# A change to a kernel

A Trainium2 kernel in Tile for eight cores. Each change is traced through the code before it is run; then its result is given, and at the end why.

## The inputs

From the reference program:

~~~python
D_MODEL = 1024
BATCH = 1
SEQ = 256
DEPTH = 2
N_EVEN = (DEPTH + 1) // 2
N_ODD = DEPTH // 2
EPS = 1e-6
CHUNK = 128
A_WIDTH = D_MODEL // 2
A_HEADS = 8
A_HEAD_DIM = A_WIDTH // A_HEADS
B_WIDTH = D_MODEL // 2
POOL_WINDOWS = (2, 4, 8, 16)
B_GROUPS = len(POOL_WINDOWS)
B_GROUP_DIM = B_WIDTH // B_GROUPS
IN_E = 2 * A_WIDTH + B_WIDTH
MIX_E = A_WIDTH + B_WIDTH
C_WIDTH = D_MODEL
CONV_K = 31
D_FF_DENSE = 2816
N_EXPERTS = 8
TOP_K = 2
D_FF_EXPERT = 3584
kernel_name = "hybrid_gmlp_pool_conformer_moe_trunk"
_drawn_inputs = setup_float32
def setup_float32(seed: int = 0) -> dict:
    key = jax.random.key(0)
    ks = iter(jax.random.split(key, 40))
    f32 = jnp.float32
    def nrm(shape, fan_in):
        return jax.random.normal(next(ks), shape, f32) * (fan_in ** -0.5)
    def gain(shape):
        return 1.0 + 0.05 * jax.random.normal(next(ks), shape, f32)
    def bias(shape):
        return 0.02 * jax.random.normal(next(ks), shape, f32)
    tri = jnp.tril(jnp.ones((CHUNK, CHUNK), f32))
    return {
        "x": jax.random.normal(next(ks), (BATCH, SEQ, D_MODEL), f32),
        "norm_mix_e": gain((N_EVEN, D_MODEL)),
        "w_in_e": nrm((N_EVEN, D_MODEL, IN_E), D_MODEL),
        "sgu_norm": gain((N_EVEN, A_WIDTH)),
        "w_spatial": nrm((N_EVEN, A_HEADS, CHUNK, CHUNK), CHUNK) * tri,
        "b_spatial": gain((N_EVEN, A_HEADS, CHUNK)),
        "w_pool": nrm((N_EVEN, B_GROUPS, B_GROUP_DIM, B_GROUP_DIM), B_GROUP_DIM),
        "pool_scale": gain((N_EVEN, B_WIDTH)),
        "w_out_e": nrm((N_EVEN, MIX_E, D_MODEL), MIX_E),
        "norm_ffn_e": gain((N_EVEN, D_MODEL)),
        "w_gate_d": nrm((N_EVEN, D_MODEL, D_FF_DENSE), D_MODEL),
        "w_up_d": nrm((N_EVEN, D_MODEL, D_FF_DENSE), D_MODEL),
        "w_down_d": nrm((N_EVEN, D_FF_DENSE, D_MODEL), D_FF_DENSE),
        "norm_mix_o": gain((N_ODD, D_MODEL)),
        "w_pw1": nrm((N_ODD, D_MODEL, 2 * C_WIDTH), D_MODEL),
        "b_pw1": bias((N_ODD, 2 * C_WIDTH)),
        "w_dw": nrm((N_ODD, CONV_K, C_WIDTH), CONV_K),
        "b_dw": bias((N_ODD, C_WIDTH)),
        "ln_g": gain((N_ODD, C_WIDTH)),
        "ln_b": bias((N_ODD, C_WIDTH)),
        "w_pw2": nrm((N_ODD, C_WIDTH, D_MODEL), C_WIDTH),
        "b_pw2": bias((N_ODD, D_MODEL)),
        "norm_ffn_o": gain((N_ODD, D_MODEL)),
        "w_router": nrm((N_ODD, D_MODEL, N_EXPERTS), D_MODEL),
        "w_gate_x": nrm((N_ODD, N_EXPERTS, D_MODEL, D_FF_EXPERT), D_MODEL),
        "w_up_x": nrm((N_ODD, N_EXPERTS, D_MODEL, D_FF_EXPERT), D_MODEL),
        "w_down_x": nrm((N_ODD, N_EXPERTS, D_FF_EXPERT, D_MODEL), D_FF_EXPERT),
        "norm_final": gain((D_MODEL,)),
    }
def setup_float32(seed=0):
    import zlib
    import numpy as np
    out = dict(_drawn_inputs(seed))
    spreads = {}
    factors = {'sgu_norm': 2.767, 'ln_b': 4.752, 'b_pw2': 4.061}
    for name, (base, spread) in spreads.items():
        noise = np.random.default_rng([zlib.crc32(name.encode()), seed]).standard_normal(out[name].shape)
        drawn = base * np.exp(spread * noise) if base else spread * noise
        out[name] = __import__('jax').numpy.asarray(drawn.astype(out[name].dtype))
    for name, factor in factors.items():
        out[name] = (out[name] * factor).astype(out[name].dtype)
    return out
def setup_inputs():
    return {k: jnp.asarray(v).astype(jnp.bfloat16) for k, v in setup_float32(0).items()}
~~~

## The kernel

This version passes the check below. Parts that the changes do not touch are left out, as marked.

~~~python
import numpy as np
from concourse import mybir
import concourse.bass as bass
BF = mybir.dt.bfloat16
F32 = mybir.dt.float32
I32 = mybir.dt.int32
FH = mybir.dt.float16
ALU = mybir.AluOpType
ACT = mybir.ActivationFunctionType
AX = mybir.AxisListType
ALL8 = ("core_a", "core_b", "hbm")
GROUPS = [list(range(8))]
EPS = 1e-6
WINDOWS = (2, 4, 8, 16)
def input_shard_spec():
    return {
        "sgu_norm": (None, ALL8),
        "w_spatial": (None, ALL8, None, None),
        "b_spatial": (None, ALL8, None),
        "w_out_e": (None, None, ALL8),
        "w_gate_d": (None, None, ALL8),
        "w_up_d": (None, None, ALL8),
# ... lines 23 to 34 left out
def _tables():
# ... lines 36 to 45 left out
    for r in range(8):
        hot[r, :, r] = 1.0
    return tab, hot.reshape(8 * 128, 8)
def kernel(tc, ins, outs):
    nc = tc.nc
# ... lines 51 to 55 left out
    pools = [
        tc.sbuf_pool(name="sb", bufs=1),
        tc.sbuf_pool(name="wring", bufs=13),
        tc.psum_pool(name="ps", bufs=5),
        tc.psum_pool(name="pt", bufs=2),
        tc.psum_pool(name="pw", bufs=1),
    ]
    sb, ring, psp, ptp, pwp = [p.__enter__() for p in pools]
    BIG = {"junk", "junkD", "ovf", "xg2", "ys2", "esel", "xt", "xT", "ev1", "ev2", "yp", "rsb", "ev4", "ev5", "ht", "yo", "rsx", "fr", "ot"}
    TMP = {"junk3", "sl3", "atT", "G2", "Gw2", "St2", "rsB2", "tg3", "at3", "xm2", "rsB", "tgs", "tvs", "rB1D", "rB2D", "rBlD", "mrBD", "h2b", "h2bg", "xsg", "rB1", "rB2", "rBl", "mrB", "hs1", "hs2", "t1_0", "t1_1", "t1_2", "t2", "tg", "tv", "th1", "xc", "mu", "mu2", "var", "rsl", "xm", "h3q", "h4", "h4q"}
    def S(shape, dt, name):
        if name in BIG:
            return sb.tile(shape, dt, name=name, tag="big", bufs=7)
        if name in TMP:
            return sb.tile(shape, dt, name=name, tag="tmp", bufs=9)
        return sb.tile(shape, dt, name=name)
    def PS(name="ps"):
        return psp.tile([128, 512], F32, name="ps")
    def PT(dt=BF):
        return ptp.tile([128, 1024], dt, name="pt")
    sync, act, pool, dve, pe = nc.sync, nc.scalar, nc.gpsimd, nc.vector, nc.tensor
    CAP = 96
    CW = (768, 256)
    OFF = (0, 768)
    PER = (5, 16)
# ... lines 81 to 98 left out
    wps = pwp.tile([128, 512], F32, name="wps")
    pend = [None]
    def mm(*a, **k):
        pend[0] = pe.matmul(*a, **k)
        return pend[0]
    def warm(n):
        with tc.issue_after(pend[0].ins):
            for _ in range(n):
                pe.matmul(wps[:], wz[:, 0:128], wz[:], start=True, stop=True)
    for _ in range(6):
        mm(wps[:], wz[:, 0:128], wz[:], start=True, stop=True)
    pio = PS()
    mm(pio[:, 0:128], ones[:], tri, start=True, stop=True)
    iota = S([128, 128], FH, "iota")
    iota = iota[:]
    x = ins["x"]
    rowA = S([32, 128], BF, "rowA")
    dve.memset(rowA[:], 0.0)
    rows = S([128, 128], BF, "rows")
    dve.memset(rows[:], 0.0)
    R = {}
    rpos = 0
    def addrows(name, ap, n, q=None):
        nonlocal rpos
        (q or sync).dma_start(out=rows[rpos:rpos + n, :], in_=ap if isinstance(ap, bass.AP) else ap[:])
        R[name] = rpos
        rpos += n
    rowG = S([8, 128], BF, "rowG")
    xt = S([128, 2, 1024], BF, "xt")
    sync.dma_start(out=xt[:, 0, :], in_=x[0, 0:128, :])
    act.dma_start(out=rowG[:], in_=ins["norm_mix_e"][0].rearrange("(k p) -> k p", p=128))
    act.dma_start(out=xt[:, 1, :], in_=x[0, 128:256, :])
    win = S([128, 8, 192], BF, "win")
    wsrc = ins["w_in_e"][0].rearrange("(k p) n -> p k n", p=128)
    for i, q in ((1, act), (0, sync), (2, sync)):
        q.dma_start(out=win[:, :, i * 64:(i + 1) * 64], in_=wsrc[:, :, bass.ds(pid * 64 + 512 * i, 64)])
    sync.dma_start(out=rowA[8:9, :], in_=ins["b_spatial"][0])
    sync.dma_start(out=rowA[9:13, :], in_=ins["pool_scale"][0].rearrange("(k p) -> k p", p=128))
    sync.dma_start(out=rowA[13:14, :], in_=ins["norm_ffn_e"][:, bass.ds(pid * 128, 128)])
    cst = S([128, 384], FH, "cst")
    sync.dma_start(out=cst[:], in_=tab[bass.ds(pid * 128, 128), :])
    m00, m01, m11 = cst[:, 0:128], cst[:, 128:256], cst[:, 256:384]
    wsp = S([128, 128], BF, "wsp")
    sync.dma_start(out=wsp[:], in_=ins["w_spatial"][0, 0])
    gB = S([128, 64], BF, "gB")
    sync.dma_start(out=gB[:], in_=ins["sgu_norm"][0, :].partition_broadcast(128))
    wpl = S([128, 4, 128], BF, "wpl")
    sync.dma_start(out=wpl[:], in_=ins["w_pool"][0].rearrange("g c d -> (g c) d").rearrange("(p j) d -> p j d", j=4))
    wob = S([128, 4, 128], BF, "wob")
    wo = ins["w_out_e"][0]
    woA = S([128, 8, 128], FH, "woA")
    woa = S([64, 8, 128], BF, "woa")
    sync.dma_start(out=woa[:], in_=wo[0:512, :].rearrange("(r p) n -> p r n", p=64))
    xs = S([128, 2, 128], BF, "xs")
    wgu = [ring.tile([128, 8, 352], BF, name="wblk") for _ in range(2)]
    def ld(out_, in_):
        return lambda: sync.dma_start(out=out_, in_=in_)
    rl = []
    def lrow(name, ap, n):
        nonlocal rpos
        rl.append(ld(rows[rpos:rpos + n, :], ap if isinstance(ap, bass.AP) else ap[:]))
        R[name] = rpos
        rpos += n
    rpos = 0
    lrow("gmown", ins["norm_mix_o"][:, bass.ds(pid * 128, 128)], 1)
    lrow("b1", ins["b_pw1"][0].rearrange("(h n) -> h n", h=2)[:, bass.ds(pid * 128, 128)], 2)
    lrow("wdw", ins["w_dw"][0], 31)
    lrow("gfown", ins["norm_ffn_o"][:, bass.ds(pid * 128, 128)], 1)
    lrow("bdw", ins["b_dw"], 1)
    lrow("lng", ins["ln_g"], 1)
    lrow("lnb", ins["ln_b"], 1)
    lrow("bp2", ins["b_pw2"], 1)
    pool.tensor_copy(xs[:], xt[:, :, bass.ds(pid * 128, 128)])
    lvG = []
    def vecs(src, n, name, ptr=None):
        ptr = ptr if ptr is not None else PT()
        pend[0] = pe.transpose(ptr[:, 0:n], src[0:n, :], ident[0:n, 0:n])
        v = S([128, n], F32, name)
        lvG.append(dve.tensor_copy(v[:], ptr[:, 0:n]))
        return v
    todo = []
    dsrcs = [ins[n][0].rearrange("(k p) n -> p k n", p=128) for n in ("w_gate_d", "w_up_d")]
    def gu(i, k0, k1):
        return ld(wgu[i][:, k0:k1], dsrcs[i][:, k0:k1])
    gu(0, 0, 2)()
    gu(0, 2, 4)()
    gu(0, 4, 6)()
    todo += [ld(wob[:], wo[512:1024, :].rearrange("(g p) n -> p g n", p=128)),
             gu(0, 6, 8), gu(1, 0, 4), gu(1, 4, 8)]
    gsrc = ins["w_gate_x"][0, 0].rearrange("(k p) f -> p k f", p=128)
    usrc = ins["w_up_x"][0, 0].rearrange("(k p) f -> p k f", p=128)
    dsrc = ins["w_down_x"][0, 0].rearrange("(k p) d -> p k d", p=128)
    gblk, ublk = [], []
    def xload(kind, f, k0, n):
        def go():
            lst = gblk if kind == "g" else ublk
            if k0 == 0:
                lst.append(ring.tile([128, 8, 512], BF, name="wblk"))
            src = gsrc if kind == "g" else usrc
            return sync.dma_start(out=lst[f][:, k0:k0 + n, :], in_=src[:, k0:k0 + n, f * 512:(f + 1) * 512])
        return go
    dblk = ([], [])
    def dload(h, k0, n):
        def go():
            if k0 % PER[h] == 0:
                dblk[h].append(ring.tile([128, PER[h], CW[h]], BF, name="wblk"))
            k = k0 % PER[h]
            return sync.dma_start(out=dblk[h][k0 // PER[h]][:, k:k + n, :], in_=dsrc[:, k0:k0 + n, OFF[h]:OFF[h] + CW[h]])
        return go
    atoms = [(kk, f, k) for f in range(5) for kk in ("g", "u") for k in range(8)]
    xq = [xload(kk, f, k0, 4) for f in (5, 6) for kk in ("g", "u") for k0 in (0, 4)]
    for t in range(0, 25, 5):
        xq += [dload(0, t, 3), dload(0, t + 3, 2)]
    xq += [dload(0, 25, 3), dload(1, 0, 8), dload(1, 8, 8), dload(1, 16, 8), dload(1, 24, 2), dload(1, 26, 2)]
    def release(fns, gate):
        for fn in fns:
            d = fn()
            tc.add_manual_dep(d.ins, gate.ins.name, mybir.DependencyInfo(mybir.DependencyClass.Sync, mybir.DependencyReason.DATA), reason="pace")
    def bulk(n, gate):
        take = atoms[:n]
        del atoms[:n]
        while take:
            kk, f, k = take.pop(0)
            m = 1
            if take and take[0] == (kk, f, k + 1):
                take.pop(0)
                m = 2
            release([xload(kk, f, k, m)], gate)
    lastq = [None]
    def rsq(v, name, fill=()):
        y, ya, yy, t, q, o = [S([128, 2], F32, name + k) for k in ("y", "a", "s", "t", "q", "o")]
        fill = list(fill)
        def step(fn):
            if fill:
                g = fill.pop(0)()
                with tc.issue_after(g.ins):
                    i = fn()
                for nx in fill[:1]:
                    fill[0] = lambda nx=nx, i=i: after(i, nx)
                return i
            return fn()
        def after(i, nx):
            with tc.issue_after(i.ins):
                return nx()
        step(lambda: dve.tensor_scalar(y[:].bitcast(I32), v[:].bitcast(I32), -0.5, 1597063007.0, ALU.mult, ALU.add))
        step(lambda: dve.tensor_tensor(yy[:], y[:], y[:], ALU.mult))
        dve.tensor_scalar(ya[:], y[:], 0.43356223, None, ALU.mult)
        step(lambda: dve.tensor_tensor(t[:], yy[:], v[:], ALU.mult))
        step(lambda: dve.scalar_tensor_tensor(q[:], t[:], -3.14774150, t[:], ALU.add, ALU.mult))
        lastq[0] = dve.scalar_tensor_tensor(o[:], q[:], 4.45423322, ya[:], ALU.add, ALU.mult)
        return o
    def rs_of(ss, name, scale, fill=()):
        v = S([128, 2], F32, name + "v")
        dve.tensor_scalar(v[:], ss, scale, EPS, ALU.mult, ALU.add)
        return rsq(v, name, fill)
    def bcast(col, name, pout=None, off=0):
        D = S([128, 2, 128], FH, name + "D")
        for c in range(2):
            dve.tensor_scalar(D[:, c, :], ident, col[:, c:c + 1], None, ALU.mult)
        p = pout if pout is not None else PS()
        for c in range(2):
            mm(p[:, off + c * 128:off + (c + 1) * 128], onesH[:], D[:, c, :], start=True, stop=True)
        return p
    svall = S([128, 8, 2], F32, "svall")
    ev1 = S([128, 8, 256], FH, "ev1")
    ev2 = S([128, 8, 256], FH, "ev2")
    sa1 = S([128, 8, 2], F32, "sa1")
    ccm = tc.collective(replica_groups=GROUPS, shared_outs=[svall[:], ev1[:], ev2[:], sa1[:]], sems=4)
    cc = ccm.__enter__()
    xT = S([128, 8, 256], FH, "xT")
    xevs = []
    px = [PT(), PT()]
    for c in range(2):
        if c == 1:
            with tc.issue_after(pend[0].ins):
                vG = vecs(rowG, 8, "vG", psp.tile([128, 1024], BF, name="ps"))
        for k in range(8):
            pend[0] = pe.transpose(px[k // 4][:, (k % 4) * 256 + c * 128:(k % 4) * 256 + (c + 1) * 128], xt[:, c, k * 128:(k + 1) * 128], ident)
    xdve = []
    for kk in range(8):
        src, gk = px[kk // 4][:, (kk % 4) * 256:(kk % 4 + 1) * 256], vG[:, kk:kk + 1]
        if kk < 4:
            xdve.append(lambda kk=kk, src=src, gk=gk: dve.tensor_scalar(xT[:, kk, :], src, gk, None, ALU.mult))
        else:
            xevs.append(lambda kk=kk, src=src, gk=gk: act.activation(xT[:, kk, :], src, ACT.Copy, scale=gk))
    ssx = S([128, 2], F32, "ssx")
    junk = S([128, 1024], BF, "junk")
    junkD = S([128, 1024], BF, "junkD")
    junk2 = S([128, 128], BF, "junk2")
    lsq = act.activation(junk[:], xt[:, 0, :], ACT.Square, scale=1.0 / 32.0, accum_out=ssx[:, 0:1])
    lsd = dve.scalar_tensor_tensor(junkD[:], xt[:, 1, :], 1.0 / 1024.0, xt[:, 1, :], ALU.mult, ALU.mult, accum_out=ssx[:, 1:2])
    with tc.issue_after(lsq.ins):
        for go in xevs:
            go()
    with tc.issue_after(lvG[0].ins):
        rs0 = rs_of(ssx[:], "rs0", 1.0, xdve)
    lastq0 = lastq[0]
    identH = S([128, 128], FH, "identH")
    with tc.issue_after(lastq0.ins):
        dve.tensor_copy(identH[:], ident)
        dve.tensor_copy(iota, pio[:, 0:128])
    identH = identH[:]
    uv = S([128, 2, 128], F32, "uv")
    z = S([128, 2, 64], FH, "z")
    ssv = S([128, 2], F32, "ssv")
    pin = [PS(), PS()]
    for n, k in enumerate((0, 4, 1, 5, 2, 6, 3, 7)):
        for c in range(2):
            mm(pin[c][:, 0:128], xT[:, k, c * 128:(c + 1) * 128], win[:, k, 0:128], start=(n == 0), stop=(n == 7))
    pz = PS()
    for c in range(2):
        for k in range(8):
            lpin = mm(pz[:, c * 64:(c + 1) * 64], xT[:, k, c * 128:(c + 1) * 128], win[:, k, 128:192], start=(k == 0), stop=(k == 7))
    for c in range(2):
        lgelu = act.activation(uv[:, c, :], pin[c][:, 0:128], ACT.Gelu_apprx_tanh, scale=rs0[:, c:c + 1])
        last_ssv = dve.scalar_tensor_tensor(junk2[:, c * 64:(c + 1) * 64], uv[:, c, 64:128], 1.0 / 512.0, uv[:, c, 64:128], ALU.mult, ALU.mult, accum_out=ssv[:, c:c + 1])
    with tc.issue_after(last_ssv.ins):
# ... lines 316 to 319 left out
    def gather(k, dst, src):
        i = cc.remote_dma_broadcast_einops(dst, src, remote_sem=cc.sems[k], repeat="R p f -> S p R f")
        cc.wait_inc(cc.sems[k], i, acquire=[dst])
# ... lines 323 to 346 left out
    with tc.issue_after(lgelu.ins):
        act.copy(wplT[:].rearrange("p g (i j) -> p j g i", j=4), ptr[:, 0:512].rearrange("p (j g i) -> p j g i", j=4, g=4))
        for g in range(4):
            act.activation(wobs[:, g, :], wob[:, g, :], ACT.Copy, scale=vA[:, 9 + g:10 + g])
    warm(8)
    def fold():
        for half in range(2):
            p = PS()
            for j in range(4):
                r = half * 4 + j
                g, h = r // 2, r % 2
                mm(p[64:128, j * 128:(j + 1) * 128], wplT[:, g, h * 64:(h + 1) * 64], wobs[:, g, :], start=True, stop=True)
            lwo = act.copy(woA[64:128, half * 4:half * 4 + 4, :].rearrange("p r n -> p (r n)"), p[64:128, :])
        with tc.issue_after(lwo.ins):
            act.activation(prime[:, 1:2], uv[0:1, 1, 0:1], ACT.Silu)
# ... lines 362 to 364 left out
    tc.add_manual_dep(lwa.ins, lsvs.ins.name, mybir.DependencyInfo(mybir.DependencyClass.Sync, mybir.DependencyReason.DATA), reason="pace")
# ... lines 366 to 390 left out
    wd = ring.tile([128, 3, 1024], BF, name="wblk")
# ... lines 392 to 412 left out
    def own_ss(src, name):
        q = S([128, 256], BF, "hs" + name)
        act.activation(q[:], src, ACT.Square)
        pl = PS()
        for c in range(2):
            mm(pl[:, c:c + 1], q[:, c * 128:(c + 1) * 128], ones[:, 0:1], start=True, stop=True)
        ss = S([128, 2], F32, "ss" + name)
        return ss, act.copy(ss[:], pl[:, 0:2])
    ss1, g2 = own_ss(h1[:], "1")
    i1 = cc.remote_dma_broadcast_einops(ev2[:], hb1[:], remote_sem=cc.sems[2], repeat="R p f -> S p R f")
# ... lines 423 to 437 left out
    def rstd_small(sa, name):
        st = S([128, 2], F32, name + "t")
        first = dve.tensor_reduce(st[:], sa[:].rearrange("p r c -> p c r"), axis=AX.X, op=ALU.add)
        return rs_of(st[:], name + "r", 1.0 / 1024.0), first
    def V(name, k=0):
        i = R[name] + k
        return vec[:, i:i + 1]
    actT = S([128, 3, 256], FH, "actT")
    rs1, first1 = rstd_small(sa1, "rB1")
    rB1 = S([128, 256], F32, "rB1")
    for f in range(3):
        fs = 128 if f < 2 else 96
        p = PS()
        for part in range(2):
# ... lines 452 to 454 left out
            if f == 0 and part == 0:
# ... lines 456 to 463 left out
                for k in range(15):
                    dg = pool.tensor_scalar(diag[:, k, :], ident, hbd[:, k:k + 1], None, ALU.mult)
                    if k == 0:
                        tc.add_manual_dep(dg.ins, first1.ins.name, mybir.DependencyInfo(mybir.DependencyClass.Sync, mybir.DependencyReason.DATA), reason="pace")
            if f == 1 and part == 0:
                with tc.issue_after(pend[0].ins):
                    pb1 = bcast(rs1, "rB1")
                act.copy(rB1[:], pb1[:, 0:256])
                fl0()
        def fl(f=f, p=p, fs=fs):
            t1 = S([128, 256], F32, f"t1_{f}")
            dve.tensor_tensor(t1[0:fs], p[0:fs, 0:256], rB1[0:fs], ALU.mult)
            s1 = S([128, 256], FH, f"s1_{f}")
            act.activation(s1[0:fs], t1[0:fs], ACT.Silu)
            dve.tensor_tensor(actT[0:fs, f, :], p[0:fs, 256:512], s1[0:fs], ALU.mult)
# ... lines 479 to 488 left out
    for d2 in range(4):
        if d2 % 2 == 0:
            g3d = dve.tensor_copy(yp[:, d2 * 2:d2 * 2 + 2, :].rearrange("p a t -> p (a t)"), pd[d2][:])
        else:
            g3 = act.copy(yp[:, d2 * 2:d2 * 2 + 2, :].rearrange("p a t -> p (a t)"), pd[d2][:])
    rsb = S([128, 8, 256], FH, "rsb")
    ev4 = S([128, 8, 256], FH, "ev4")
# ... lines 496 to 539 left out
    tvs = S([128, 256], F32, "tvs")
    act.copy(tgs[:], pga[:, 0:256])
    act.copy(tvs[:], pva[:, 0:256])
    dve.tensor_tensor(tg[:], tgs[:], rB2, ALU.mult)
    th = S([128, 256], FH, "th")
# ... lines 545 to 625 left out
    with tc.issue_after(pend[0].ins):
        for c in range(2):
            pend[0] = pe.transpose(ptr[:, c * 128:(c + 1) * 128], hb3[:, c * 128:(c + 1) * 128], identH)
    g7 = act.copy(payl[:], pl[:, 0:16].rearrange("p (c e) -> p c e", c=2))
    with tc.issue_after(g7.ins):
        act.activation(h3q[:], h3[:], ACT.Square)
# ... lines 632 to 636 left out
    dve.tensor_copy(pay[:].rearrange("p c d -> p (c d)"), ptr[:, 0:256])
    act.copy(past[:], pl2[:, 0:2])
    i1 = cc.remote_dma_broadcast_einops(lgr[:].rearrange("p r c e -> p r (c e)"), payl[:].rearrange("p c e -> p (c e)"), remote_sem=cc.sems[2], repeat="R p f -> S p R f")
    i2 = cc.remote_dma_broadcast_einops(ht[:].rearrange("p r c d -> p r (c d)"), pay[:].rearrange("p c d -> p (c d)"), remote_sem=cc.sems[3], repeat="R p f -> S p R f")
# ... lines 641 to 646 left out
    bulk(len(atoms), g7)
    release(xq, g7)
    L = S([128, 2, 8], F32, "L")
    dve.tensor_reduce(L[:], lgr[:].rearrange("p r c e -> p c e r"), axis=AX.X, op=ALU.add)
# ... lines 651 to 671 left out
    G = S([128, 2, CAP], FH, "G")
# ... lines 673 to 675 left out
    for r4 in range(4):
        p = PS()
        for j in range(2):
            r = r4 * 2 + j
            for c in range(2):
                mm(p[:, j * CAP:(j + 1) * CAP], ht[:, r, c, :], G[:, c, :], start=(c == 0), stop=(c == 1))
        dst = xg[:, r4 * 2:r4 * 2 + 2, :].rearrange("p r s -> p (r s)")
        if r4 % 2 == 0:
            lxg = dve.tensor_copy(dst, p[:, 0:2 * CAP])
        else:
            act.copy(dst, p[:, 0:2 * CAP])
    dve.tensor_copy(cnt[:], pq[0:1, 4:5])
    with tc.issue_after(lxg.ins):
        ss3 = S([128, 2], F32, "ss3")
        dve.tensor_reduce(ss3[:], str_[:].rearrange("p r c -> p c r"), axis=AX.X, op=ALU.add)
        rs3 = rs_of(ss3[:], "rs3", 1.0 / 1024.0)
        rsw = S([128, 2, 128], FH, "rsw")
        for c in range(2):
            lrw = dve.tensor_scalar(rsw[:, c, :], onesH[:], rs3[:, c:c + 1], None, ALU.mult)
    rsB = S([128, 2, CAP], F32, "rsB")
    aT = S([128, 28, CAP], FH, "aT")
    for f in range(7):
        for i2 in range(2):
            p = PS()
            if f == 0 and i2 == 0:
                for k in range(8):
                    for j in range(2):
                        for part, blk in ((0, gblk[f]), (1, ublk[f])):
                            o = part * 2 * CAP + j * CAP
                            mm(p[:, o:o + CAP], blk[:, k, j * 128:(j + 1) * 128], xg[:, k, :], start=(k == 0 and j == 0 and part == 0), stop=(k == 7), skip_group_check=True)
            for j in range(2 if f or i2 else 0):
                for part, blk in ((0, gblk[f]), (1, ublk[f])):
                    o = part * 2 * CAP + j * CAP
                    for k in range(8):
                        fo = (i2 * 2 + j) * 128
                        mm(p[:, o:o + CAP], blk[:, k, fo:fo + 128], xg[:, k, :], start=(k == 0), stop=(k == 7))
            if f == 0 and i2 == 1:
                with tc.issue_after(pend[0].ins):
                    prs = PS()
                    for c in range(2):
                        mm(prs[:, 0:CAP], rsw[:, c, :], G[:, c, :], start=(c == 0), stop=(c == 1))
                dve.tensor_copy(rsB[:, 0, :], prs[:, 0:CAP])
                lrB = dve.tensor_copy(rsB[:, 1, :], prs[:, 0:CAP])
            def gate(p=p):
                sl2 = sb.tile([128, 2 * CAP], FH, name="sl2", bufs=3)
                tg2 = sb.tile([128, 2 * CAP], F32, name="tg2", bufs=3)
                dve.tensor_tensor(tg2[:], p[:, 0:2 * CAP], rsB[:].rearrange("p a s -> p (a s)"), ALU.mult)
                act.activation(sl2[:], tg2[:], ACT.Silu)
                return sl2
            def up(sl2, ft, p=p):
                dve.tensor_tensor(aT[:, ft:ft + 2, :].rearrange("p a t -> p (a t)"), p[:, 2 * CAP:4 * CAP], sl2[:], ALU.mult)
            ft = f * 4 + i2 * 2
            if ft == 0:
                gate0, up0 = gate, up
                continue
            if ft == 2:
                up0(gate0(), 0)
            sl2 = gate()
            if f == 0 and i2 == 1:
                gat = tc.issue_after(lrB.ins)
                gat.__enter__()
                dve.tensor_tensor(is1[:], le[:], m8[:, :, 0], ALU.is_ge)
                dl = S([128, 2], F32, "dl")
                dve.tensor_tensor(dl[:], m8[:, :, 0], m8[:, :, 1], ALU.subtract)
                dve.tensor_tensor(dl[:], dl[:], rs3[:], ALU.mult)
                tht = S([128, 2], F32, "tht")
                act.activation(tht[:], dl[:], ACT.Tanh, scale=0.5)
                gt = S([128, 2], F32, "gt")
                dve.tensor_scalar(gt[:], tht[:], -0.5, 0.5, ALU.mult, ALU.add)
                dve.tensor_tensor(gt[:], gt[:], msk[:], ALU.mult)
                dve.tensor_tensor(is1[:], is1[:], tht[:], ALU.mult)
                dve.tensor_tensor(gt[:], gt[:], is1[:], ALU.add)
                dve.tensor_tensor(gt[:], gt[:], rs3[:], ALU.mult)
                Gw = S([128, 2, CAP], FH, "Gw")
                for c in range(2):
                    dve.tensor_scalar(Gw[:, c, :], iota[:, 0:CAP], pos[:, c:c + 1], gt[:, c:c + 1], ALU.is_equal, ALU.mult)
                St = S([CAP, 256], FH, "St")
                ptr = PT(FH)
                for c in range(2):
                    pe.transpose(ptr[0:CAP, c * 128:(c + 1) * 128], Gw[:, c, :], identH)
                dve.tensor_copy(St[:], ptr[0:CAP, 0:256])
                h3b = S([128, 256], FH, "h3b")
                dve.tensor_copy(h3b[:], h3[:])
                esel = S([128, 8, 128], FH, "esel")
                for r in range(8):
                    ei = pool.tensor_scalar(esel[:, r, :], ident, hotT[:, r:r + 1], None, ALU.mult)
                    if r == 0:
                        tc.add_manual_dep(ei.ins, lrB.ins.name, mybir.DependencyInfo(mybir.DependencyClass.Sync, mybir.DependencyReason.DATA), reason="pace")
                gat.__exit__(None, None, None)
                ovf = S([128, 2, 1024], FH, "ovf")
                zo = pool.memset(ovf[:], 0.0)
                tc.add_manual_dep(zo.ins, lrB.ins.name, mybir.DependencyInfo(mybir.DependencyClass.Sync, mybir.DependencyReason.DATA), reason="pace")
                nv = nc.values_load(cnt[:], min_val=0, max_val=256)
            up(sl2, ft)
    def resid(h):
        if h == 0:
            b = [PS(), PS(), PS()]
            ch = [(0, 0, 512, b[0][:], True), (1, 0, 512, b[1][:], False), (0, 512, 256, b[2][:, 0:256], True), (1, 512, 256, b[2][:, 256:512], True)]
        else:
            ch = [(c, 0, 256, PS()[:, 0:256], c == 0) for c in range(2)]
        for n, (c, o, w, acc, viadve) in enumerate(ch):
            e = (OFF[h] + o) // 128
            mm(acc, h3b[:, c * 128:(c + 1) * 128], esel[:, e:e + w // 128, :].rearrange("p r d -> p (r d)"), start=(n != 3), stop=False, skip_group_check=True)
            if not viadve:
                mm(acc, identH, ovf[:, c, OFF[h] + o:OFF[h] + o + w], start=False, stop=False, skip_group_check=True)
        return ch
    def tail(h, ysb, ch):
        dw = CW[h] // 8
        for c, o, w, acc, viadve in ch:
            mm(acc, St[:, c * 128:(c + 1) * 128], ysb[:, o:o + w], start=False, stop=True, skip_group_check=True)
        for c, o, w, acc, viadve in ch:
            done = 0
            while done < w:
                col = o + done
                r, d0 = col // dw, col % dw
                if d0 or w - done < dw:
                    n = min(dw - d0, w - done)
                    dst, src = yo[h][:, r, c, d0:d0 + n], acc[:, done:done + n]
                    add = ovf[:, c, OFF[h] + col:OFF[h] + col + n]
                else:
                    m = (w - done) // dw
                    n = m * dw
                    dst = yo[h][:, r:r + m, c, :]
                    src = acc[:, done:done + n].rearrange("p (r d) -> p r d", d=dw)
                    add = ovf[:, c, OFF[h] + col:OFF[h] + col + n].rearrange("p (r d) -> p r d", d=dw)
                if viadve:
                    lev = dve.tensor_tensor(dst, src, add, ALU.add)
                else:
                    leva = act.copy(dst, src)
                done += n
        i = cc.remote_dma_broadcast_einops(rsx[h].rearrange("p r c d -> p r (c d)"), yo[h].rearrange("p r c d -> p r (c d)"), remote_sem=cc.sems[h], rearrange="R p S f -> S p R f")
        cc.wait_inc(cc.sems[h], i, acquire=[rsx[h].rearrange("p r c d -> p r (c d)")])
        return lev, leva
    junk3 = S([128, 256], BF, "junk3")
    def tail2(h):
        dw = CW[h] // 8
        p = PS()
        for r in range(8):
            mm(p[:, 0:2 * dw], ident, rsx[h][:, r].rearrange("p c d -> p (c d)"), start=(r == 0), stop=(r == 7))
        for c in range(2):
            act.activation(junk3[:, c * dw:(c + 1) * dw], p[:, c * dw:(c + 1) * dw], ACT.Square, accum_out=fst[:, h * 2 + c:h * 2 + c + 1])
        g = gfB[:, 0:96] if h == 0 else gfB[:, 96:128]
        for c in range(2):
            dve.tensor_tensor(fpay[h][:, c, :], p[:, c * dw:(c + 1) * dw], g, ALU.mult)
        if h == 1:
            ist = cc.remote_dma_broadcast_einops(fsr[:], fst[:], remote_sem=cc.sems[4], repeat="R p f -> S p R f")
        i = cc.remote_dma_broadcast_einops(fr[h].rearrange("p r c d -> p r (c d)"), fpay[h][:].rearrange("p c d -> p (c d)"), remote_sem=cc.sems[2 + h], repeat="R p f -> S p R f")
        if h == 1:
            cc.wait_inc(cc.sems[4], ist, acquire=[fsr[:]])
        return i
    ya = [PS(), PS()]
    for ft in range(28):
        for dt in range(6):
            mm(ya[dt // 3][:, (dt % 3) * CAP:(dt % 3 + 1) * CAP], dblk[0][ft // 5][:, ft % 5, dt * 128:(dt + 1) * 128], aT[:, ft, :], start=(ft == 0 and dt % 3 == 0), stop=(ft == 27), skip_group_check=True)
    def parts(name):
        t = S([128, 2048], FH, name)
        return [t[:, OFF[h] * 2:(OFF[h] + CW[h]) * 2].rearrange("p (r c d) -> p r c d", r=8, c=2) for h in range(2)]
    rsx, fr, yo = parts("rsx"), parts("fr"), parts("yo")
    fsr = S([128, 8, 4], F32, "fsr")
    fpay = [S([128, 2, CW[h] // 8], FH, f"fpay{h}") for h in range(2)]
    fst = S([128, 4], F32, "fst")
    ccm = tc.collective(replica_groups=GROUPS, shared_outs=[rsx[0], rsx[1], fr[0], fr[1], fsr[:]], sems=5)
    cc = ccm.__enter__()
    C2 = 80
    po2 = S([128, 2], F32, "po2")
    G2 = S([128, 2, C2], FH, "G2")
    Gw2 = S([128, 2, C2], FH, "Gw2")
    xg2 = S([128, 8, C2], FH, "xg2")
    rs2 = S([C2, 1], F32, "rs2")
    St2 = S([C2, 256], FH, "St2")
    sl3 = S([C2, 512], FH, "sl3")
    at3 = S([C2, 512], FH, "at3")
    atT = S([128, 4, C2], FH, "atT")
    ys2 = S([C2, 1024], FH, "ys2")
    w2 = [ring.tile([128, 8, 512], BF, name="wblk") for _ in range(3)]
    with tc.If(nv > CAP):
        dve.tensor_scalar(po2[:], pos[:], -float(CAP), None, ALU.add)
        with tc.For_i(0, 2, 1):
            for c in range(2):
                dve.tensor_scalar(G2[:, c, :], iota[:, 0:C2], po2[:, c:c + 1], msk[:, c:c + 1], ALU.is_equal, ALU.mult)
                dve.tensor_scalar(Gw2[:, c, :], iota[:, 0:C2], po2[:, c:c + 1], gt[:, c:c + 1], ALU.is_equal, ALU.mult)
            for half in range(2):
                p = PS()
                for j in range(4):
                    for c in range(2):
                        mm(p[:, j * C2:(j + 1) * C2], ht[:, half * 4 + j, c, :], G2[:, c, :], start=(c == 0), stop=(c == 1))
                dve.tensor_copy(xg2[:, half * 4:half * 4 + 4, :].rearrange("p r s -> p (r s)"), p[:, 0:4 * C2])
            p = PS()
            for c in range(2):
                mm(p[0:C2, 0:1], G2[:, c, :], rsw[:, c, 0:1], start=(c == 0), stop=(c == 1))
            dve.tensor_copy(rs2[:], p[0:C2, 0:1])
            ptr = PT(FH)
            for c in range(2):
                pe.transpose(ptr[0:C2, c * 128:(c + 1) * 128], Gw2[:, c, :], identH)
            dve.tensor_copy(St2[:], ptr[0:C2, 0:256])
            y0, y1 = PS(), PS()
            for yy in (y0, y1):
                mm(yy[0:C2], wz[:, 0:C2], wz[:], start=True, stop=False, skip_group_check=True)
            with tc.For_i(0, 7, 1) as f:
                sync.dma_start(out=w2[0][:], in_=gsrc[:, :, bass.ds(f * 512, 512)])
                sync.dma_start(out=w2[1][:], in_=usrc[:, :, bass.ds(f * 512, 512)])
                sync.dma_start(out=w2[2][:].rearrange("p (a h) d -> p a (h d)", h=2), in_=dsrc[:, bass.ds(f * 4, 4), :])
                pg, pu = PS(), PS()
                for p, w in ((pg, w2[0]), (pu, w2[1])):
                    for k in range(8):
                        mm(p[0:C2], xg2[:, k, :], w[:, k, :], start=(k == 0), stop=(k == 7))
                act.activation(sl3[:], pg[0:C2], ACT.Silu, scale=rs2[:])
                dve.tensor_tensor(at3[:], pu[0:C2], sl3[:], ALU.mult)
                ptr = PT(FH)
                for j in range(4):
                    pe.transpose(ptr[:, j * C2:(j + 1) * C2], at3[:, j * 128:(j + 1) * 128], identH[0:C2, 0:C2])
                dve.tensor_copy(atT[:].rearrange("p a s -> p (a s)"), ptr[:, 0:4 * C2])
                for j in range(4):
                    for half, yy in ((0, y0), (1, y1)):
                        mm(yy[0:C2], atT[:, j, :], w2[2][:, j * 2 + half, :], start=False, stop=(j == 3), skip_group_check=True)
            dve.tensor_copy(ys2[:, 0:512], y0[0:C2])
            dve.tensor_copy(ys2[:, 512:1024], y1[0:C2])
            for c in range(2):
                for half in range(2):
                    p = PS()
                    mm(p[:], St2[:, c * 128:(c + 1) * 128], ys2[:, half * 512:(half + 1) * 512], start=True, stop=True)
                    o = ovf[:, c, half * 512:(half + 1) * 512]
                    dve.tensor_tensor(o, p[:], o, ALU.add)
            dve.tensor_scalar(po2[:], po2[:], -float(C2), None, ALU.add)
    ppA = resid(0)
    yT = S([128, 6, CAP], FH, "yT")
    for i in range(2):
        act.copy(yT[:, i * 3:i * 3 + 3, :].rearrange("p a s -> p (a s)"), ya[i][:, 0:3 * CAP])
    with tc.issue_after(pend[0].ins):
        ptr = PT(FH)
        for dt in range(6):
            pend[0] = pe.transpose(ptr[0:CAP, dt * 128:(dt + 1) * 128], yT[:, dt, :], identH)
    ysA = S([CAP, 768], FH, "ysA")
    dve.tensor_copy(ysA[:], ptr[0:CAP, 0:768])
    tail(0, ysA, ppA)
    yb = [PS(), PS()]
    for ft in range(28):
        if ft == 16:
            ppB = resid(1)
        for dt in range(2):
            mm(yb[dt][:, 0:CAP], dblk[1][ft // 16][:, ft % 16, dt * 128:(dt + 1) * 128], aT[:, ft, :], start=(ft == 0), stop=(ft == 27), skip_group_check=True)
    yTB = [S([128, CAP], FH, f"yTB{i}") for i in range(2)]
    dve.tensor_copy(yTB[0][:], yb[0][:, 0:CAP])
    act.copy(yTB[1][:], yb[1][:, 0:CAP])
    ysB = S([CAP, 256], FH, "ysB")
    for i in range(2):
        ptr = PT(FH)
        pend[0] = pe.transpose(ptr[0:CAP, 0:128], yTB[i][:], identH)
        (act.copy if i else dve.tensor_copy)(ysB[:, i * 128:(i + 1) * 128], ptr[0:CAP, 0:128])
    lev1 = tail(1, ysB, ppB)
    with tc.issue_after(lev1[0].ins), tc.issue_after(lev1[1].ins), tc.issue_after(pend[0].ins):
        i0 = tail2(0)
    warm(6)
    i1 = tail2(1)
    cc.wait_inc(cc.sems[2], i0, acquire=[fr[0]])
    cc.wait_inc(cc.sems[3], i1, acquire=[fr[1]])
    ccm.__exit__(None, None, None)
    fs_ = S([128, 2], F32, "fs_")
    dve.tensor_reduce(fs_[:], fsr[:].rearrange("p r (h c) -> p c r h", h=2), axis=AX.XY, op=ALU.add)
    fs2 = rs_of(fs_[:], "fs2", 1.0 / 1024.0)
    ot = S([128, 2, 1024], BF, "ot")
    def fin(eng, h, c, r0, r1):
        dw = CW[h] // 8
        dst = ot[:, c, OFF[h] + r0 * dw:OFF[h] + r1 * dw].rearrange("p (r d) -> p r d", d=dw)
        src = fr[h][:, r0:r1, c, :]
        if eng is act:
            act.activation(dst, src, ACT.Copy, scale=fs2[:, c:c + 1])
        else:
            dve.tensor_scalar(dst, src, fs2[:, c:c + 1], None, ALU.mult)
    o3 = out[0].rearrange("(c p) n -> p c n", p=128)
    fin(dve, 0, 0, 0, 8)
    fin(act, 0, 1, 0, 4)
    sync.dma_start(out=o3[:, 0, 0:768], in_=ot[:, 0, 0:768])
    fin(dve, 0, 1, 4, 8)
    act.dma_start(out=o3[:, 1, 0:768], in_=ot[:, 1, 0:768])
    fin(dve, 1, 0, 0, 8)
    fin(dve, 1, 1, 0, 8)
    sync.dma_start(out=o3[:, :, 768:1024], in_=ot[:, :, 768:1024])
    for p_ in reversed(pools):
        p_.__exit__(None, None, None)
~~~

## The check

Each version is built for the chip and then run in the instruction-level simulator with its race detector on. The run must end, and the outputs must be finite and agree with the reference within bounds. A version can fail by a data race, a semaphore race, a deadlock, NaN or inf, wrong values, a read of memory that it has not written, or a refusal by the build. The simulator fills memory that was never written with NaN and refuses most reads of bytes that still belong to an earlier tile. Tile gives a tile its slot at its first write; tiles of one tag take their slots in the order in which the code first writes them, while other ready work may be reordered; a deadlock over slots is found when the kernel is built.

## Change 1, to the kernel above

~~~diff
--- before.py
+++ after.py
@@ -209,7 +209,7 @@
     xq = [xload(kk, f, k0, 4) for f in (5, 6) for kk in ("g", "u") for k0 in (0, 4)]
     for t in range(0, 25, 5):
         xq += [dload(0, t, 3), dload(0, t + 3, 2)]
-    xq += [dload(0, 25, 3), dload(1, 0, 8), dload(1, 8, 8), dload(1, 16, 8), dload(1, 24, 2), dload(1, 26, 2)]
+    xq += [dload(0, 25, 2), dload(0, 27, 1), dload(1, 0, 8), dload(1, 8, 8), dload(1, 16, 8), dload(1, 24, 2), dload(1, 26, 2)]
     def release(fns, gate):
         for fn in fns:
             d = fn()
@@ -776,9 +776,11 @@
         for n, (c, o, w, acc, viadve) in enumerate(ch):
             e = (OFF[h] + o) // 128
             mm(acc, h3b[:, c * 128:(c + 1) * 128], esel[:, e:e + w // 128, :].rearrange("p r d -> p (r d)"), start=(n != 3), stop=False, skip_group_check=True)
+        return ch
+    def spill(h, ch):
+        for c, o, w, acc, viadve in ch:
             if not viadve:
                 mm(acc, identH, ovf[:, c, OFF[h] + o:OFF[h] + o + w], start=False, stop=False, skip_group_check=True)
-        return ch
     def tail(h, ysb, ch):
         dw = CW[h] // 8
         for c, o, w, acc, viadve in ch:
@@ -825,6 +827,8 @@
         return i
     ya = [PS(), PS()]
     for ft in range(28):
+        if ft == 24:
+            ppA = resid(0)
         for dt in range(6):
             mm(ya[dt // 3][:, (dt % 3) * CAP:(dt % 3 + 1) * CAP], dblk[0][ft // 5][:, ft % 5, dt * 128:(dt + 1) * 128], aT[:, ft, :], start=(ft == 0 and dt % 3 == 0), stop=(ft == 27), skip_group_check=True)
     def parts(name):
@@ -836,6 +840,9 @@
     fst = S([128, 4], F32, "fst")
     ccm = tc.collective(replica_groups=GROUPS, shared_outs=[rsx[0], rsx[1], fr[0], fr[1], fsr[:]], sems=5)
     cc = ccm.__enter__()
+    yT = S([128, 6, CAP], FH, "yT")
+    for i in range(2):
+        act.copy(yT[:, i * 3:i * 3 + 3, :].rearrange("p a s -> p (a s)"), ya[i][:, 0:3 * CAP])
     C2 = 80
     po2 = S([128, 2], F32, "po2")
     G2 = S([128, 2, C2], FH, "G2")
@@ -848,6 +855,7 @@
     atT = S([128, 4, C2], FH, "atT")
     ys2 = S([C2, 1024], FH, "ys2")
     w2 = [ring.tile([128, 8, 512], BF, name="wblk") for _ in range(3)]
+    q2 = [PS(), PS()]
     with tc.If(nv > CAP):
         dve.tensor_scalar(po2[:], pos[:], -float(CAP), None, ALU.add)
         with tc.For_i(0, 2, 1):
@@ -855,12 +863,12 @@
                 dve.tensor_scalar(G2[:, c, :], iota[:, 0:C2], po2[:, c:c + 1], msk[:, c:c + 1], ALU.is_equal, ALU.mult)
                 dve.tensor_scalar(Gw2[:, c, :], iota[:, 0:C2], po2[:, c:c + 1], gt[:, c:c + 1], ALU.is_equal, ALU.mult)
             for half in range(2):
-                p = PS()
+                p = q2[half]
                 for j in range(4):
                     for c in range(2):
                         mm(p[:, j * C2:(j + 1) * C2], ht[:, half * 4 + j, c, :], G2[:, c, :], start=(c == 0), stop=(c == 1))
                 dve.tensor_copy(xg2[:, half * 4:half * 4 + 4, :].rearrange("p r s -> p (r s)"), p[:, 0:4 * C2])
-            p = PS()
+            p = q2[0]
             for c in range(2):
                 mm(p[0:C2, 0:1], G2[:, c, :], rsw[:, c, 0:1], start=(c == 0), stop=(c == 1))
             dve.tensor_copy(rs2[:], p[0:C2, 0:1])
@@ -868,14 +876,14 @@
             for c in range(2):
                 pe.transpose(ptr[0:C2, c * 128:(c + 1) * 128], Gw2[:, c, :], identH)
             dve.tensor_copy(St2[:], ptr[0:C2, 0:256])
-            y0, y1 = PS(), PS()
+            y0, y1 = wps, ptp.tile([128, 512], F32, name="pt")
             for yy in (y0, y1):
                 mm(yy[0:C2], wz[:, 0:C2], wz[:], start=True, stop=False, skip_group_check=True)
             with tc.For_i(0, 7, 1) as f:
                 sync.dma_start(out=w2[0][:], in_=gsrc[:, :, bass.ds(f * 512, 512)])
                 sync.dma_start(out=w2[1][:], in_=usrc[:, :, bass.ds(f * 512, 512)])
                 sync.dma_start(out=w2[2][:].rearrange("p (a h) d -> p a (h d)", h=2), in_=dsrc[:, bass.ds(f * 4, 4), :])
-                pg, pu = PS(), PS()
+                pg, pu = q2
                 for p, w in ((pg, w2[0]), (pu, w2[1])):
                     for k in range(8):
                         mm(p[0:C2], xg2[:, k, :], w[:, k, :], start=(k == 0), stop=(k == 7))
@@ -892,15 +900,12 @@
             dve.tensor_copy(ys2[:, 512:1024], y1[0:C2])
             for c in range(2):
                 for half in range(2):
-                    p = PS()
+                    p = q2[half]
                     mm(p[:], St2[:, c * 128:(c + 1) * 128], ys2[:, half * 512:(half + 1) * 512], start=True, stop=True)
                     o = ovf[:, c, half * 512:(half + 1) * 512]
                     dve.tensor_tensor(o, p[:], o, ALU.add)
             dve.tensor_scalar(po2[:], po2[:], -float(C2), None, ALU.add)
-    ppA = resid(0)
-    yT = S([128, 6, CAP], FH, "yT")
-    for i in range(2):
-        act.copy(yT[:, i * 3:i * 3 + 3, :].rearrange("p a s -> p (a s)"), ya[i][:, 0:3 * CAP])
+    spill(0, ppA)
     with tc.issue_after(pend[0].ins):
         ptr = PT(FH)
         for dt in range(6):
@@ -912,6 +917,7 @@
     for ft in range(28):
         if ft == 16:
             ppB = resid(1)
+            spill(1, ppB)
         for dt in range(2):
             mm(yb[dt][:, 0:CAP], dblk[1][ft // 16][:, ft % 16, dt * 128:(dt + 1) * 128], aT[:, ft, :], start=(ft == 0), stop=(ft == 27), skip_group_check=True)
     yTB = [S([128, CAP], FH, f"yTB{i}") for i in range(2)]
@@ -943,9 +949,11 @@
         else:
             dve.tensor_scalar(dst, src, fs2[:, c:c + 1], None, ALU.mult)
     o3 = out[0].rearrange("(c p) n -> p c n", p=128)
-    fin(dve, 0, 0, 0, 8)
+    fin(dve, 0, 0, 0, 4)
     fin(act, 0, 1, 0, 4)
-    sync.dma_start(out=o3[:, 0, 0:768], in_=ot[:, 0, 0:768])
+    sync.dma_start(out=o3[:, 0, 0:384], in_=ot[:, 0, 0:384])
+    fin(dve, 0, 0, 4, 8)
+    sync.dma_start(out=o3[:, 0, 384:768], in_=ot[:, 0, 384:768])
     fin(dve, 0, 1, 4, 8)
     act.dma_start(out=o3[:, 1, 0:768], in_=ot[:, 1, 0:768])
     fin(dve, 1, 0, 0, 8)
~~~

### Trace

1. The diff, in order.
   - `xq`: `dload(0, 25, 3)` becomes `dload(0, 25, 2), dload(0, 27, 1)`. This touches the last `dblk[0]` block, ring tag `wblk`.
   - `resid` loses the `ovf` matmul, which moves to a new `spill(h, ch)`.
   - `resid(0)` is called at `ft == 24` of the `ya` loop, so three `ps` banks are opened earlier.
   - The `yT` tile and its two ACT copies out of `ya` move ahead of the `If`.
   - `q2 = [PS(), PS()]` is made before the `If` and replaces every `PS()` inside it but those of `y0, y1`.
   - `y0, y1` become `wps` and a `pt` tile of [128, 512] F32.
   - After the `If`, `spill(0, ppA)` stands where `resid(0)` stood. `spill(1, ppB)` follows `resid(1)`.
   - `fin(dve, 0, 0, 0, 8)` is cut into 0:4 and 4:8, with two DMAs.

2. The load split. Does each piece land where the `ya` loop reads? For `k0 = 25`, `25 % 5 == 0` appends block 5 and fills k 0:2. For `k0 = 27`, `27 % 5 = 2`, so nothing is appended, the block is `27 // 5 = 5`, and k 2:3 is filled. The reads at ft 25, 26 and 27 take `dblk[0][5][:, 0]`, `[:, 1]` and `[:, 2]`. All three are written. Ring tiles are first written in the same order as before, since the second piece opens no tile. `release` adds the `g7` edge to each piece.

3. `ps` slots (five) up to the `If`. `ya` takes two at ft 0. At ft 24 `resid(0)` takes `b[0]`, `b[1]`, `b[2]`, which makes five. The earlier holders are the gate tiles `p` and `prs`. They are freed by `up` and the `rsB` copies, all of which are coded before the `ya` loop and need nothing from it. At ft 24 `ya` is still accumulating and no sixth bank is asked for until `q2`. Does `q2` then wait on something behind itself? Its first write is in the `If`. The `ya` slots are freed by `act.copy(yT[:, i * 3:...], ya[i][:, 0:3 * CAP])`, now coded before the `If`, and those copies wait only on the `ft == 27` matmuls. So `q2` gets the `ya` banks and no cycle forms. Had the `yT` copies stayed below the `If`, demand would have been seven against five; the move is what pays for it.

4. `resid(0)` operands at ft 24. `h3b` is written by `dve.tensor_copy(h3b[:], h3[:])`, and `esel` by eight pool instructions, the first gated on `lrB`, all inside the f = 0 gate section. Both precede the `ya` loop in code. `ovf` is no longer read here. For the `esel` slot, tag `big` has 7. The tiles live around the `If` are `ht`, `esel`, `ovf`, `rsx`, `fr`, `xg2` and `ys2`, which is seven; reading `esel` earlier adds none and lengthens none.

5. Accumulation bits. The Trainium skill's PSUM page says that a starting matmul clears the bits of its whole bank over the quadrants it writes. `ya` has two banks and the `b` tiles three others, so starts at ft 24 do not clear `ya`'s partial sums. In `b[2]`, n = 2 starts (columns 0:256) and n = 3 has `start=False` on columns 256:512, whose bits are clear, so it overwrites. Only n = 1 has `viadve` False; `spill(0)` adds `ovf[:, 1, 0:512]` into `b[1]` with `start=False`, after n = 1 set its bits. Then `tail` adds `St` times `ysb`. For n = 0, 2 and 3, DVE adds `ovf`. Each chunk receives `ovf` exactly once. For h = 1, c = 1 gets it from `spill(1)` and c = 0 from DVE. No chunk is left out or doubled.

6. Does `spill` see the final `ovf`? It is coded after the `If`, where `dve.tensor_tensor(o, p[:], o, ALU.add)` writes it, and after the pool memset. Tile orders that read-after-write. `resid(0)` being ahead of the `If` is harmless, because it reads neither `ovf` nor any tile written inside.

7. Inside the `If`, `q2` reuse. In the outer body, `q2[0]` carries half 0 and DVE copies it to `xg2`. `q2[1]` carries half 1. Then `q2[0]` holds the `rs2` column, copied by DVE, followed by `pg` in the inner loop (read by ACT), `pu` in `q2[1]` (read by DVE), and finally St2 products by `half`. Each next write is a start matmul on the same tile, so Tile puts it behind the preceding read. Across trips the loop back edge is a full barrier. At trip 0, a middle trip and trip 6 of `f`, `pg` and `pu` start afresh at k = 0 and stop at k = 7. No sum is carried in `q2`.

8. `y0 = wps`, `y1` a `pt` tile. Is `wps` being written by warm-up matmuls while it holds a sum? All `warm` calls are on the same PE queue outside the `If`, and the block is scheduled as a unit. The zero matmul `mm(yy[0:C2], wz[:, 0:C2], wz[:], start=True, ...)` sets rows 0:80 to zero before any `start=False` use, in each outer trip. After the block, `warm(6)` overwrites `wps`, and Tile puts it behind the `ys2` copy. A TensorE write and a DVE read of this bank are therefore never concurrent. Shape: 512 F32 is 2 KiB, one bank; the `pt` tile has the same 2 KiB as [128, 1024] BF.

9. `pt` slots (two). The Gw2 `ptr` is freed by the `St2` copy. `y1` takes one slot and holds it through the inner loop. The inner `ptr` takes the other and is freed each trip by the `atT` copy. The peak is two, and the `atT` copy needs nothing from `y1`. It fits, with none spare.

10. A skipped `If`. Can `yb` land on `ya`'s old bank before ACT has read `ya`, if the waits on ACT sit inside the skipped block? Between them in the code stand the six transposes `pe.transpose(ptr[0:CAP, ...], yT[:, dt, :], identH)` outside the `If`. They read `yT` and so wait for both copies out of `ya`, and `yb` follows them in the code. If PE keeps that order, that closes it independently of how `q2` is released.

11. `ps` slots after the `If`. `b` holds three. `yb` takes two from `q2`. `resid(1)` at ft 16 needs two of the three `b` banks, freed by the evacuations in `tail(0)`. Those are coded before and wait on `St`, `ysA` and `ovf`. No instruction of the `yb` loop feeds them, so there is no loop of waits.

12. `issue_after(pend[0].ins)` after the `If`: `spill(0)` calls `mm` once, so `pend[0]` is a matmul outside the block, not one inside the loop. Good.

13. `fin`. `dw = 96`: r 0:4 writes columns 0:384 and r 4:8 writes 384:768, matching the two DMAs into `o3[:, 0, ...]`. Column range 0:768 is covered once. The DVE write of 384:768 and the DMA read of 0:384 are disjoint. `fs2` precedes both.

14. Legality: matmuls write PSUM in F32, `act.copy` reads PSUM, and no pool or DMA operand is in PSUM. `yT` only moves; its size is unchanged, so SBUF does not grow.

15. Weighing. No step left a fault. The riskiest new arrangement is all five `ps` banks held at ft 24, with `q2` waiting on `ya`. The line that closes it is `act.copy(yT[:, i * 3:i * 3 + 3, :]..., ya[i][:, 0:3 * CAP])`, placed ahead of the `If`. Next is `wps` as an accumulator, closed by the zero start matmul. A remaining doubt is tiles made outside and first written inside the `If`, which rests on Tile's handling of such tiles. The forecast is that the version passes.

Verdict before the run: it passes the check (chance of passing: 86 in 100).

### Result

The version passed the check.

## Why change 1 passed

A near version deadlocked:

~~~text
concourse.bass_interp.DeadlockException: Deadlock detected!
Tile ps_1855 (needed by I-1837, BassTileConditionalBlock from kernel.py::855) is waiting for a slot of tag 'ps' (without tag= or offset=, a tile's tag is its name) of pool 'ps' (bufs=5); only 3 of that tag's slots are held (by ps_1784, ps_1785, ps_1786), but this control-flow block can't start until as many are free as its body uses.
If the tiles on a line above must be live at the same time, raise bufs= for their tag or give some of them another tag.
Core 0, ins I-1951, InstMatmult from kernel.py::102 deadlocked waiting for instruction I-1946, InstTensorTensor from kernel.py::902 to complete in instruction I-1951
[cut]
~~~

From that version to this one (the hunks that bear on the fault; 2 others are left out):

~~~diff
--- before.py
+++ after.py
@@ -853,4 +856,5 @@
     ys2 = S([C2, 1024], FH, "ys2")
     w2 = [ring.tile([128, 8, 512], BF, name="wblk") for _ in range(3)]
+    q2 = [PS(), PS()]
     with tc.If(nv > CAP):
         dve.tensor_scalar(po2[:], pos[:], -float(CAP), None, ALU.add)
@@ -860,10 +864,10 @@
                 dve.tensor_scalar(Gw2[:, c, :], iota[:, 0:C2], po2[:, c:c + 1], gt[:, c:c + 1], ALU.is_equal, ALU.mult)
             for half in range(2):
-                p = PS()
+                p = q2[half]
                 for j in range(4):
                     for c in range(2):
                         mm(p[:, j * C2:(j + 1) * C2], ht[:, half * 4 + j, c, :], G2[:, c, :], start=(c == 0), stop=(c == 1))
                 dve.tensor_copy(xg2[:, half * 4:half * 4 + 4, :].rearrange("p r s -> p (r s)"), p[:, 0:4 * C2])
-            p = PS()
+            p = q2[0]
             for c in range(2):
                 mm(p[0:C2, 0:1], G2[:, c, :], rsw[:, c, 0:1], start=(c == 0), stop=(c == 1))
@@ -873,5 +877,5 @@
                 pe.transpose(ptr[0:C2, c * 128:(c + 1) * 128], Gw2[:, c, :], identH)
             dve.tensor_copy(St2[:], ptr[0:C2, 0:256])
-            y0, y1 = PS(), PS()
+            y0, y1 = wps, ptp.tile([128, 512], F32, name="pt")
             for yy in (y0, y1):
                 mm(yy[0:C2], wz[:, 0:C2], wz[:], start=True, stop=False, skip_group_check=True)
@@ -880,5 +884,5 @@
                 sync.dma_start(out=w2[1][:], in_=usrc[:, :, bass.ds(f * 512, 512)])
                 sync.dma_start(out=w2[2][:].rearrange("p (a h) d -> p a (h d)", h=2), in_=dsrc[:, bass.ds(f * 4, 4), :])
-                pg, pu = PS(), PS()
+                pg, pu = q2
                 for p, w in ((pg, w2[0]), (pu, w2[1])):
                     for k in range(8):
@@ -897,5 +901,5 @@
             for c in range(2):
                 for half in range(2):
-                    p = PS()
+                    p = q2[half]
                     mm(p[:], St2[:, c * 128:(c + 1) * 128], ys2[:, half * 512:(half + 1) * 512], start=True, stop=True)
                     o = ovf[:, c, half * 512:(half + 1) * 512]
~~~

The likeliest break is the `ps` tag, with five slots. `resid(0)`, called at `ft == 24`, opens three banks that stay held across the `If`: they are freed only by `tail(0)`, which needs `ovf`, written by `dve.tensor_tensor(o, p[:], o, ALU.add)` inside it.

The near version had the same three banks open, but its body made its own `ps` tiles. `y0, y1 = PS(), PS()` lived together with `pg, pu = PS(), PS()`: four at once, and 3 + 4 = 7. Its message says that the block waits for a slot while `ps_1784`, `ps_1785` and `ps_1786` hold three, and that it cannot start until as many are free as its body uses. That rule comes from the message. The stuck matmul waits for the `InstTensorTensor` of line 902, which by the numbering of the last hunk shown is the `ovf` addition; so the block waits for the banks and their release waits for the block. It was found at build, so no program existed.

Here `q2 = [PS(), PS()]` serves every `ps` use in the body, `wps` holds `y0`, and a `pt` tile holds `y1`. The demand is 3 + 2 = 5. The old kernel was safe because `ppA = resid(0)` stood after the block.

On a chip. No chip run of this version is shown, and a pass in the simulator leaves that open.

The trace in hindsight. Step 3 decided it with its count of five, helped by steps 8 and 9, which place `y0` and `y1` outside `ps`.

Step 3 is false in "the move is what pays for it". In the first kernel the `yT` copies stand below the `If`, and it passes although two `ya` banks and the body's four would make six. In the near version they stood there too (the three-line shift in the header of the first hunk shown fits their move), yet the message lists only three held slots, none beyond the three of `resid(0)`. What pays is cutting the `ps` tiles that the body uses from eleven to two. This version with the copies left below is not run, so its "seven against five" is not shown. The trace also never states the rule that the block needs its slots free before it starts.

The pass shows that the build accepts tiles made outside and first written inside the `If`, which was step 15's doubt; nothing shown says whether any core ran the body.

To carry over. When work that holds PSUM tiles is moved ahead of a Tile `If`, add the tiles held across it to all the tiles of that tag that the body uses, not only those live at once, and check whether releasing the held tiles needs the body's result.
